# A change to a kernel

A Trainium2 kernel in raw Bass. Each change is traced through the code before it is run; then its result is given, and at the end why.

## The inputs

From the reference program:

~~~python
D_MODEL = 2048
BATCH = 1
SEQ = 256
DEPTH = 1
GRID_W = 64
CTX_LEN = 256
EPS = 1e-6
F32 = jnp.float32
SSD_D_INNER = 2048
SSD_HEADDIM = 64
SSD_HEADS = SSD_D_INNER // SSD_HEADDIM
SSD_GROUPS = 4
SSD_STATE = 128
SSD_CHUNK = 128
SSD_CONV = 5
SSD_GN = SSD_GROUPS * SSD_STATE
SSD_XBC = SSD_D_INNER + 2 * SSD_GN
HY_WIDTH = 2048
HY_ORDER = 2
HY_SHORT = 3
HY_EMB = 33
HY_BANDS = (HY_EMB - 1) // 2
HY_FILTER_HIDDEN = 64
HY_DECAY_TARGET = 1e-2
HY_FAST_DECAY_PCT = 0.3
HY_SLOW_DECAY_PCT = 1.5
N_BRANCH = 2
COL_Z = 0
COL_XBC = COL_Z + SSD_D_INNER
COL_DT = COL_XBC + SSD_XBC
COL_HY = COL_DT + 2 * SSD_HEADS
COL_GATE = COL_HY + (HY_ORDER + 1) * HY_WIDTH
IN_COLS = COL_GATE + N_BRANCH * D_MODEL
MOE_GROUPS = 4
MOE_PER_GROUP = 4
MOE_EXPERTS = MOE_GROUPS * MOE_PER_GROUP
MOE_HIDDEN = 512
MOE_TOPK = 2
kernel_name = 'hybrid_ssd_hyena_hmoe_dit_block'
~~~

The reference program's inputs, by name, type and shape:

~~~text
x: float32 [1, 256, 2048]
c: float32 [1, 2048]
ctx: float32 [1, 256, 2048]
c_ctx: float32 [2048]
ada_w: float32 [1, 2048, 12288]
ada_b: float32 [1, 12288]
norm1_g: float32 [1, 2048]
w_in: float32 [1, 2048, 15424]
ssd_conv_w: float32 [1, 5, 3072]
ssd_conv_b: float32 [1, 3072]
ssd_dt_bias: float32 [1, 2, 32]
ssd_a_log: float32 [1, 2, 32]
ssd_d: float32 [1, 32]
ssd_norm_g: float32 [1, 2048]
w_ssd_out: float32 [1, 2048, 2048]
hy_conv_w: float32 [1, 3, 6144]
hy_conv_b: float32 [1, 6144]
hy_f_w1: float32 [1, 33, 64]
hy_f_b1: float32 [1, 64]
hy_f_freq1: float32 [1, 64]
hy_f_w2: float32 [1, 64, 64]
hy_f_b2: float32 [1, 64]
hy_f_freq2: float32 [1, 64]
hy_f_w3: float32 [1, 64, 8192]
hy_bias: float32 [1, 2, 2048]
w_hy_out: float32 [1, 2048, 2048]
gate_b: float32 [1, 4096]
w_o: float32 [1, 2048, 2048]
norm2_g: float32 [1, 2048]
moe_w_rg: float32 [1, 2048, 4]
moe_b_rg: float32 [1, 4]
moe_w_re: float32 [1, 2048, 16]
moe_b_re: float32 [1, 16]
moe_w_gate: float32 [1, 16, 2048, 512]
moe_w_up: float32 [1, 16, 2048, 512]
moe_w_down: float32 [1, 16, 512, 2048]
final_g: float32 [2048]
~~~

## The kernel

This version passes the check below. Parts that the changes do not touch are left out, as marked.

~~~python
import math
from contextlib import ExitStack
import numpy as np
import concourse.bass as bass
from concourse import mybir
F32 = mybir.dt.float32
F32R = mybir.dt.float32r
ACT = mybir.ActivationFunctionType
ALU = mybir.AluOpType
AX_X = mybir.AxisListType.X
ds = bass.ds
P = 128
D = 2048
L = 256
KT = D // P
TT = L // P
GRID_W = 64
ROWS = L // GRID_W
# ... lines 19 to 34 left out
PADW = GRID_W + 4
XPAD = ROWS * PADW
CPAD = L + 4
# ... lines 38 to 48 left out
def shape_constants():
# ... lines 50 to 57 left out
    decay = np.exp(-t[:, None] * deltas[None, :]).astype(np.float32)
    j = np.arange(P)
    order = [j, j + 1, L - 1 - j, np.where(j == 0, L - 1, L - j)]
    dec = np.stack([decay[o] for o in order], axis=1)
# ... lines 62 to 68 left out
    at = L / 2 - 0.5 - n
# ... lines 70 to 78 left out
    return {"tri": as32(tri.transpose(1, 0, 2)), "feats": as32(feats.T), "decay": as32(dec),
# ... lines 80 to 88 left out
    def at(self, back=0):
# ... lines 90 to 102 left out
class Stream:
# ... lines 104 to 111 left out
    def hi(self, j, a):
        return self.k.w_hi[:, j % HL, :].rearrange("p (a n) -> p a n", a=a)
    def lo(self, j, a):
        return self.k.w_lo[:, j % HL, :].rearrange("p (a n) -> p a n", a=a)
# ... lines 116 to 126 left out
                sp.sem_inc(self.slots_free, 1)
                if j + RAW < per:
                    self.load(sp, j, src(i, j + RAW))
                elif last:
                    self.load(sp, j, following(j + RAW - per))
                else:
                    self.load(sp, j, src(i + 1, j + RAW - per))
        if iters > 1:
            with sp.Fori(0, iters - 1) as i:
                one(i, False)
        one(iters - 1, True)
    def split_hi(self, act, i, per, j):
        self.wait_full(act, i, per, j)
        act.wait_ge(self.w_used, i * per + (j + 1 + self.base))
        act.activation(self.k.w_hi[:, j % HL, :], self.k.raw[:, j % RAW, :], ACT.Copy).then_inc(self.hi_ready, 1)
    def split_lo(self, dve, i, per, j):
        dve.wait_ge(self.hi_ready, i * per + (j + 1 + self.base))
        dve.tensor_tensor(self.k.w_lo[:, j % HL, :], self.k.raw[:, j % RAW, :],
                          self.k.w_hi[:, j % HL, :].bitcast(F32), ALU.subtract).then_inc(self.lo_ready, 1)
def mm3(pe, out, lhs, rhs, start, stop):
    pe.matmul(out, lhs[0], rhs[0], start=start, stop=False)
    pe.matmul(out, lhs[0], rhs[1], start=False, stop=False)
    return pe.matmul(out, lhs[1], rhs[0], start=False, stop=stop)
def build(nc, io, consts):
    ctx = ExitStack()
    with ctx:
        k = Box()
        addr = [(nc.sbuf_base + 63) // 64 * 64]
        end = nc.sbuf_usable_end
        def place(name, shape, dt=F32, at=None):
            size = -(-4 * int(np.prod(shape[1:])) // 32) * 32
            where = addr[0] if at is None else at
            t = nc.alloc_sbuf_tensor_at(name, list(shape), dt, offset=where)
            assert where + size <= end, (name, where + size - end)
            if at is None:
                addr[0] += size
            k.where[name] = (where, where + size)
            return t
        def after(name):
            return k.where[name][1]
        def sem(name):
            return ctx.enter_context(nc.semaphore(name))
        def sems(phase, *names):
            return [sem(f"{phase}_{n}") for n in names]
        k.where = {}
        k.pool_turn = sem("pool_turn")
        k.own = Steps(sem("dve_own"))
        k.psum = [ctx.enter_context(nc.psum_tensor(f"bank{b}", [P, 512], F32)) for b in range(8)]
# ... lines 175 to 182 stand in the diff
        k.modc = place("modc", [P, 2, KT, 2])
        k.cpad = place("cpad", [P, KT, 32])
        k.small = place("small", [P, 64])
        k.hmid = place("hmid", [P, L])
        free = addr[0]
        st = Stream(k, sem)
        def vec(name, tile, of=None):
            c = VEC_AT[name] + tile
            return k.vcol[:, c:c + 1] if of is None else k.vcol[of, c:c + 1]
        ada_w = wview(io["ada_w"][0])
        w_in = wview(io["w_in"][0])
        def ada_src(i, j):
            return ada_w[:, j // 2:j // 2 + 1, ds(i * D + (j % 2) * SUB, SUB)]
        def ada_strips(pe, bank, j, w):
            kt = j // 2
            for n in range(2):
                strip = 2 * (j % 2) + n
                mm = pe.matmul(bank[32 * strip:32 * strip + 32, :], k.cpad[:, kt, :], w[:, 0, n * 512:(n + 1) * 512],
                               start=(kt == 0), stop=(kt == KT - 1))
            return mm
        def col_src(w, c0, cols_per_iter, i, j):
            cb, q = j // 4, j % 4
            return w[:, 4 * q:4 * q + 4, ds(i * cols_per_iter + c0 + cb * 256, 256)]
        def row_src(w, c0, cols_per_iter, i, j):
            cb, q = j // 8, j % 8
            return w[:, 2 * q:2 * q + 2, ds(i * cols_per_iter + c0 + cb * 512, 512)]
        def xbc_src(i, j):
            return col_src(w_in, COL_XBC, 512, i, j)
        def z_src(i, j):
            return row_src(w_in, 0, GC, i, j)
        toks = place("p1_toks", [P, 4, D], at=free)
        mrow = place("p1_mrow", [P, 2, 512], at=after("p1_toks"))
        rows = place("p1_rows", [P, VEC_SLOTS, P], at=after("p1_mrow"))
        junk = place("p1_junk", [P, D], at=k.where["h_lo"][0])
        feats = place("p1_feats", [EMB, 2 * L], at=after("p1_rows"))
        fw1 = place("p1_fw1", [EMB, FILT], at=after("p1_feats"))
        fw2 = place("p1_fw2", [P, FILT], at=after("p1_fw1"))
        fvec = place("p1_fvec", [P, 4], at=after("p1_fw2"))
        farg = place("p1_farg", [P, 2, L], at=after("p1_fvec"))
        full = place("p1_full", [P, 4, 512], at=k.where["p1_toks"][0])
        xt = place("p1_xt", [P, KT, 2 * L], at=k.where["w_hi"][0])
        assert after("p1_xt") <= after("w_lo")
        s = Box()
        (s.in_rows, s.in_c, s.in_tok, s.in_small, s.colT, s.cols, s.cact, s.raw_used, s.mrow, s.mT, s.mod, s.act, s.h1mm, s.h1arg, s.hm, s.tokT, s.xt, s.fulls, s.hi, s.lo, s.norm) = sems(
            "p1", "in_rows", "in_c", "in_tok", "in_small", "colT", "cols", "cact", "raw_used", "mrow", "mT", "mod", "act",
            "h1mm", "h1arg", "hm", "tokT", "xt", "fulls", "hi", "lo", "norm")
        ROT = 1.5 * 2.0 ** 23
        with nc.Block() as block:
# ... lines 231 to 251 left out
            def _(pool):
# ... lines 253 to 257 left out
                for half in range(2):
                    rows_ = slice(half * FILT, (half + 1) * FILT)
                    pool.dma_start(fw2[rows_, :], io["hy_f_w2"][0]).then_inc(s.in_small, 16)
                    for n, name in enumerate(["hy_f_b1", "hy_f_freq1", "hy_f_b2", "hy_f_freq2"]):
# ... lines 262 to 264 left out
            def _(pe):
# ... lines 266 to 301 left out
                for half in range(2):
                    rows_ = slice(half * FILT, (half + 1) * FILT)
# ... lines 304 to 312 left out
            def _(act):
                own = Steps(s.act)
                act.wait_ge(s.cols, 2)
# ... lines 316 to 335 left out
                for kt in range(KT):
                    for v in range(2):
                        ins = act.activation(k.h_hi[:, v, kt, :], xt[:, kt, v * L:(v + 1) * L], ACT.Identity,
                                             bias=k.modc[:, 0, kt, v:v + 1], scale=k.modc[:, 1, kt, v:v + 1])
                    ins.then_inc(s.hi, 1)
            @block.vector
            def _(dve):
                own = k.own
                dve.memset(k.cpad[:], 0.0).then_inc(s.cols, 1)
                dve.wait_ge(s.colT, 1)
                dve.tensor_copy(k.vcol[:, 0:2 * KT], k.psum[4][:, 0:2 * KT]).then_inc(s.cols, 1)
# ... lines 347 to 349 left out
                def sine_argument(bank, b, freq):
                    own.own(dve, dve.tensor_scalar(farg[:, 0, :], bank[:, 0:L], fvec[:, b:b + 1],
# ... lines 352 to 373 left out
                dve.tensor_copy(k.vcol[:, 0:VEC_N], k.psum[4][:, 0:VEC_N]).then_inc(s.cols, 1)
# ... lines 375 to 392 left out
                dve.wait_ge(s.cols, 3)
                dve.wait_ge(s.xt, KT)
                def modulated(kt):
                    if kt >= 4:
                        dve.wait_ge(s.lo, kt - 3)
# ... lines 398 to 402 left out
                for kt in range(KT):
# ... lines 404 to 406 left out
                    dve.wait_ge(s.hi, kt + 1)
                    dve.tensor_tensor(k.h_lo[:, :, kt, :], full[:, kt % 4, :].rearrange("p (v n) -> p v n", v=2),
                                      k.h_hi[:, :, kt, :].bitcast(F32), ALU.subtract).then_inc(s.lo, 1)
# ... lines 410 to 414 left out
        pad = place("p2_pad", [P, 2, XPAD + CPAD], at=after("wdt"))
        acc = place("p2_acc", [P, 2, CH_XC], at=after("p2_pad"))
        s = Box()
        (s.padded, s.conved, s.silud, s.turned, s.tok_copied, s.zeroed,
         s.wdt) = sems(
            "p2", "padded", "conved", "silud", "turned", "tok_copied", "zeroed", "wdt")
        with nc.Block() as block:
# ... lines 422 to 427 left out
            def _(pool):
                pool.memset(pad[:], 0.0).then_inc(s.zeroed, 1)
            @block.tensor
            def _(pe):
                pe.sem_inc(st.w_used, HL)
                pe.sem_inc(s.turned, 4)
                def project(i, p, both):
                    pe.wait_ge(s.padded, i * 4 + 2 * p + 2)
                    n = 512 if both else L
                    for q in range(4):
                        j = 4 * p + q
                        pe.wait_ge(st.lo_ready, i * 8 + j + 1 + st.base)
                        for c in range(2):
                            for kk in range(4):
                                kt = 4 * q + kk
                                w = (st.hi(j, 4)[:, kk, c * P:(c + 1) * P], st.lo(j, 4)[:, kk, c * P:(c + 1) * P])
                                h = ((k.h_hi[:, :, kt, :], k.h_lo[:, :, kt, :]) if both else
                                     (k.h_hi[:, 0, kt, :], k.h_lo[:, 0, kt, :]))
                                mm = mm3(pe, k.psum[2 * p + c][:, 0:n], w, h, kt == 0, kt == KT - 1)
                        mm.then_inc(st.w_used, 1)
                def turn(i, p):
                    pe.wait_ge(s.silud, i * 4 + 2 * p + 4)
                    pe.wait_ge(s.tok_copied, i * 4 + 2 * p + 2)
                    for c in range(2):
# ... lines 452 to 454 left out
                        tr.then_inc(s.turned, 1)
# ... lines 456 to 467 left out
            def _(act):
                act.sem_inc(s.padded, 4)
                act.sem_inc(s.silud, 2)
                act.wait_ge(s.zeroed, 1)
                def copy_out(i, p, both):
                    act.wait_ge(st.w_used, i * 8 + 4 * p + 4 + HL + st.base)
                    act.wait_ge(s.conved, i * 4 + 2 * p + 2)
                    for c in range(2):
                        x = pad[:, c, 0:XPAD].rearrange("p (r n) -> p r n", r=ROWS)[:, :, 2:2 + GRID_W]
                        ins = act.activation(x, k.psum[2 * p + c][:, 0:L].rearrange("p (r n) -> p r n", r=ROWS),
                                             ACT.Copy)
                        if both:
                            ins = act.activation(pad[:, c, XPAD + 2:XPAD + 2 + L], k.psum[2 * p + c][:, L:2 * L],
                                                 ACT.Copy)
                        ins.then_inc(s.padded, 1)
                def silu(i, p, both):
                    act.wait_ge(s.conved, i * 4 + 2 * p + 4)
                    if both:
                        act.wait_ge(s.turned, i * 4 + 2 * p + 2)
                    for c in range(2):
                        dst = k.xbc_act[:, 2 * p + c, :] if both else k.ct[:, 2 * p + c, :]
                        x = acc[:, c, 0:XPAD].rearrange("p (r n) -> p r n", r=ROWS)[:, :, 0:GRID_W]
# ... lines 490 to 517 left out
            def _(dve):
                own = k.own
                dve.sem_inc(s.conved, 2)
                dve.sem_inc(s.tok_copied, 4)
                def conv(i, p, both):
                    dve.wait_ge(s.padded, i * 4 + 2 * p + 6)
# ... lines 524 to 528 left out
                    for c in range(2):
                        own.inc(dve.tensor_scalar(acc[:, c, 0:n], pad[:, c, 0:n], w(VEC_AT["ssd_conv_w"], c),
                                                  w(VEC_AT["ssd_conv_b"], c), ALU.mult, ALU.add))
                    for tap in range(1, CONV):
                        for c in range(2):
                            dve.wait_ge(own.sem, own.at(1))
                            ins = dve.scalar_tensor_tensor(
                                out=acc[:, c, 0:n], in0=pad[:, c, tap:tap + n],
# ... lines 537 to 540 left out
                    dve.sem_inc(s.conved, 2)
                def tokens(i, p):
                    for c in range(2):
                        dve.wait_ge(s.turned, i * 4 + 2 * p + c + 5)
# ... lines 545 to 567 left out
        ch, cl = k.where["h_hi"][0] + 4 * KT * L, k.where["h_lo"][0] + 4 * KT * L
# ... lines 569 to 574 left out
        hi0, lo0 = k.where["w_hi"][0], k.where["w_lo"][0]
# ... lines 576 to 590 left out
        u4 = place("p3_u", [P, 4, 256], at=k.where["p3_xw"][0])
        arow = place("p3_arow", [P, 512], at=k.where["wdt"][0])
# ... lines 593 to 603 left out
        with nc.Block() as block:
# ... lines 605 to 631 left out
            def _(pe):
                pe.wait_ge(s.dt_lo, 1)
                w = (wdt_hi.rearrange("p (kt n) -> p kt n", n=64), wdt_lo.rearrange("p (kt n) -> p kt n", n=64))
                for t in range(4):
                    src, half = t // TT, t % TT
                    for kt in range(KT):
                        h = (k.h_hi[:, src, kt, half * P:(half + 1) * P], k.h_lo[:, src, kt, half * P:(half + 1) * P])
# ... lines 639 to 644 left out
                def total(n, d, *terms):
                    for m, (table, t) in enumerate(terms):
# ... lines 647 to 660 left out
                for d, (first, second) in enumerate(((3, 2), (2, 3))):
# ... lines 662 to 664 left out
                with pe.Fori(0, GROUPS) as g:
                    def ada(part):
                        if part == 0:
                            pe.wait_ge(s.ada_row, g + 1)
                        for j in range(4 * part, 4 * part + 4):
# ... lines 670 to 688 left out
                    for bank, c, state in ((5, 0, h0[:, 0, :]), (6, 0, hin[:, 1, :]), (7, 1, hin[:, 0, :]),
                                           (1, 1, h0[:, 1, :])):
                        mm = pe.matmul(k.psum[bank][:], cgt[:, c * P:(c + 1) * P], state, start=True, stop=True)
# ... lines 692 to 899 left out
        (z.gate, z.yz, z.sq, z.ms, z.root, z.scaled, z.turned, z.full, z.hi, z.lo, z.sig, z.kept, z.kept0) = sems(
            "p4", "gate", "yz", "sq", "ms", "root", "scaled", "turned", "full", "hi", "lo", "sig", "kept", "kept0")
# ... lines 902 to 912 left out
        def hy_src(j):
            i, part, b = j // 24, j % 24 // 8, j % 8
            return w_in[:, 4 * (b % 4):4 * (b % 4) + 4, ds(i * 512 + COL_HY + part * D + (b // 4) * 256, 256)]
# ... lines 916 to 929 left out
        def gated_projection(phase, half, src, following):
# ... lines 931 to 935 left out
            with nc.Block() as block:
# ... lines 937 to 940 left out
                def _(pe):
                    with pe.Fori(0, 8) as i:
                        for j in range(8):
# ... lines 944 to 948 left out
                            for c in range(2):
                                for kk in range(4):
                                    kt = 4 * (j % 4) + kk
                                    a = ((k.h_hi[:, 0, kt, :], k.h_lo[:, 0, kt, :]) if j < 4 else
                                         (k.ys_hi[:, kt, :], k.ys_lo[:, kt, :]))
                                    cols = slice(c * P, (c + 1) * P)
                                    mm = mm3(pe, k.psum[2 * (j // 4) + c][:, 0:L],
                                             (st.hi(j, 4)[:, kk, cols], st.lo(j, 4)[:, kk, cols]), a,
# ... lines 957 to 967 left out
                                    ins = act.activation(
                                        g[:, c, :], k.psum[c][:, 0:L], ACT.Sigmoid,
                                        bias=k.vcol[:, ds(i * 2 + (VEC_AT["gate_b"] + half * KT + c), 1)])
                                ins.then_inc(s.gated, 1)
                @block.vector
                def _(dve):
                    own = k.own
                    dve.sem_inc(s.merged, 1)
                    def merge(i):
                        dve.wait_ge(s.gated, i + 2)
                        dve.wait_ge(st.w_used, i * 8 + 8 + HL + st.base)
                        for c in range(2):
                            dst = (k.merged[:, ds(i * 2 + c, 1), :] if half == 0 else
                                   prod[:, c:c + 1, :])
                            ins = dve.tensor_tensor(dst, k.psum[2 + c][:, 0:L].unsqueeze(1), g[:, c:c + 1, :], ALU.mult)
                        if half == 0:
                            ins.then_inc(s.merged, 1)
                        else:
                            own.own(dve, ins)
                            m = k.merged[:, ds(i * 2, 2), :]
                            dve.tensor_tensor(m, m, prod[:], ALU.add).then_inc(s.merged, 1)
                    for j in range(8):
                        st.split_lo(dve, 0, 8, j)
                    with dve.Fori(1, 8) as i:
                        own.enter(i, half, 1)
                        for j in range(4):
                            st.split_lo(dve, i, 8, j)
                        merge(i - 1)
                        for j in range(4, 8):
                            st.split_lo(dve, i, 8, j)
                        own.leave(8)
                    merge(7)
            st.done += 64
            st.base += 64
        fwd = place("p6_fwd", [P, 4, P], at=ch)
        spec = place("p6_spec", [P, 4, P], at=after("p6_fwd"))
        idft = place("p6_idft", [P, 4, L], at=after("p6_spec"))
        decay = place("p6_decay", [P, 4, 512], at=after("p6_idft"))
        assert after("p6_decay") <= ch + 4 * KT * L
        brow = place("p6_brow", [1, 512], at=k.where["tri"][0] + 4 * P)
        w3 = place("p6_w3", [P, 512], at=k.where["cpad"][0])
        pad = place("p6_pad", [P, 2, XPAD], at=low)
        v = place("p6_v", [P, 4, L], at=after("p6_pad"))
        x1 = place("p6_x1", [P, 4, L], at=after("p6_v"))
        x2 = place("p6_x2", [P, 4, L], at=after("p6_x1"))
        fold = place("p6_fold", [P, 4, 2, P], at=after("p6_x2"))
        tok = place("p6_tok", [P, 2, 512], at=after("p6_fold"))
# ... lines 1015 to 1024 stand in the diff
        LEAD = (CONV - HY_SHORT) // 2
        NB = 31
        def lanes(i):
            return 6 if i < 4 else 7
        with nc.Block() as block:
            @block.sync
            def _(sp):
                st.feed(sp, 1, 192, branch_src, st.lo_ready, lambda j: hyo_src(0, j))
            @block.gpsimd
            def _(pool):
                pool.wait_ge(z.lo, GROUPS)
                pool.memset(pad[:], 0.0).then_inc(s.zeroed, 1)
                def load_filter(n):
                    if n:
                        pool.wait_ge(s.bfly, n)
                    o = n % 2
                    cols = slice((n // 2) * 512, (n // 2) * 512 + 512)
                    for b in range(2):
                        pool.dma_start(w3[b * FILT:(b + 1) * FILT, :], w3_d[:, o, b, cols]).then_inc(s.w3, 16)
                    pool.dma_start(brow[:], io["hy_bias"][0, o:o + 1, cols]).then_inc(s.w3, 16)
                def load_decay(i):
                    pool.dma_start(decay[:], consts["decay"][:, :, i * 512:(i + 1) * 512]).then_inc(s.decay, 16)
                def fold_v(i):
                    pool.wait_ge(s.conved, 6 * i + 2)
                    if i:
                        pool.wait_ge(s.turned, 2 * i)
                    pool.tensor_tensor(fold[:, :, 0, :], v[:, :, 0:P], v[:, :, 255:127:-1], ALU.add)
                    pool.tensor_tensor(fold[:, :, 1, :], v[:, :, 0:P], v[:, :, 255:127:-1],
                                       ALU.subtract).then_inc(s.folded, 1)
                def fold_z(i):
                    pool.wait_ge(s.z2, i + 1)
                    pool.wait_ge(s.turned, 2 * i + 1)
                    pool.tensor_tensor(fold[:, :, 0, :], x1[:, :, 0:P], x1[:, :, 255:127:-1], ALU.add)
                    pool.tensor_tensor(fold[:, :, 1, :], x1[:, :, 0:P], x1[:, :, 255:127:-1],
                                       ALU.subtract).then_inc(s.folded, 1)
                def absolute_sum(n):
                    pool.wait_ge(s.nabs, n + 1)
                    pool.tensor_tensor(ktab[:, 0:2, :], ktab[:, 0:2, :], ktab[:, 2:4, :], ALU.add).then_inc(s.pool, 1)
                    pool.wait_ge(s.pool, n + 1)
                    pool.tensor_tensor(ktab[:, 0, :], ktab[:, 0, :], ktab[:, 1, :], ALU.add).then_inc(s.nadd, 1)
                load_filter(0)
                load_decay(0)
                pool.dma_start(fwd[:], consts["fwd"]).then_inc(s.tables, 16)
                pool.dma_start(spec[:], consts["spec"]).then_inc(s.tables, 16)
                pool.dma_start(idft[:], consts["idft"]).then_inc(s.tables, 16)
                for i in range(5):
                    if i:
# ... lines 1072 to 1082 left out
            def _(pe):
                def z_round(i):
                    if i >= 2:
                        pe.wait_ge(z.gate, i - 1)
                    for j in range(8):
                        n = 8 * i + j
                        pe.wait_ge(st.lo_ready, n + 1 + st.base)
                        for kk in range(2):
                            kt = 2 * j + kk
                            for t in range(TT):
                                tok_ = slice(t * P, (t + 1) * P)
                                mm = mm3(pe, k.psum[4 * (i % 2) + t][:], (k.h_hi[:, 0, kt, tok_], k.h_lo[:, 0, kt, tok_]),
                                         (st.hi(n, 2)[:, kk, :], st.lo(n, 2)[:, kk, :]), kt == 0, kt == KT - 1)
                        mm.then_inc(st.w_used, 1)
                def z_turn(i):
                    pe.wait_ge(z.scaled, i + 1)
                    if i:
                        pe.wait_ge(z.full, i)
                    for c in range(4):
                        for t in range(TT):
                            tr = pe.transpose(k.psum[2 + c // 2][:, (c % 2) * L + t * P:(c % 2) * L + (t + 1) * P],
                                              gz[:, t, c * P:(c + 1) * P], k.ident)
                    tr.then_inc(z.turned, 1)
                def quarter(n, q, banks, a):
                    pe.wait_ge(st.lo_ready, n + 1 + st.base)
                    for c in range(2):
                        for kk in range(4):
                            kt = 4 * q + kk
                            cols = slice(c * P, (c + 1) * P)
                            mm = mm3(pe, k.psum[banks + c][:, 0:L],
                                     (st.hi(n, 4)[:, kk, cols], st.lo(n, 4)[:, kk, cols]),
                                     (a[0][:, kt, :], a[1][:, kt, :]), kt == 0, kt == KT - 1)
                    mm.then_inc(st.w_used, 1)
                def out_slab(n):
                    b, q = out_step(n)
                    if b < 2 and q == 0:
                        pe.wait_ge(z.gate, GROUPS)
                    if b == 2 and q == 0:
                        pe.wait_ge(z.kept0, 1)
                    if b > 2 and q == 0:
                        pe.wait_ge(z.kept, b - 2)
                    if b < 2:
                        pe.wait_ge(z.lo, q + 1)
                    quarter(OUT0 + n, q, 4 + 2 * (b % 2), (k.ys_hi, k.ys_lo))
                z_round(0)
                for i in range(1, GROUPS):
                    z_round(i)
                    z_turn(i - 1)
                pe.wait_ge(z.gate, GROUPS - 1)
                for q in range(4):
                    quarter(GATE0 + q, q, 0, (k.h_hi[:, 0], k.h_lo[:, 0]))
                for n in range(32):
                    out_slab(n)
                    if n == 2:
                        z_turn(GROUPS - 1)
                pe.wait_ge(z.sig, 1)
# ... lines 1139 to 1150 stand in the diff
                                         (st.hi(j, 4)[:, kk, cols], st.lo(j, 4)[:, kk, cols]),
                                         (k.h_hi[:, 0, kt, :], k.h_lo[:, 0, kt, :]), kt == 0, kt == KT - 1)
                        mm.then_inc(st.w_used, 1)
                def filters(n):
                    if n == 0:
                        pe.wait_ge(z.kept, 7)
                    pe.wait_ge(s.w3, 48 * n + 48)
                    if n:
                        pe.wait_ge(s.prod, n)
                    for m in range(4):
                        if m >= 2:
                            pe.wait_ge(s.hmul, 4 * n + m - 1)
                        f = slice((m % 2) * FILT, (m % 2 + 1) * FILT)
                        pe.matmul(k.psum[6 + m % 2][:], k.hmid[f, (m // 2) * P:(m // 2 + 1) * P], w3[f, :],
                                  start=True, stop=True).then_inc(s.hgen, 1)
                def norms(n):
                    pe.wait_ge(s.nadd, n + 1)
                    pe.matmul(k.psum[6][0:1, :], k.ones[:, 0:1], ktab[:, 0, :], start=True, stop=True)
                    for c in range(4):
                        mm = pe.matmul(k.psum[7][:, c:c + 1], ktab[:, 0, c * P:(c + 1) * P], k.ones[:, 0:1],
                                       start=True, stop=True)
                    mm.then_inc(s.nsum, 1)
                def spectrum(n):
                    pe.wait_ge(s.bfly, n + 1)
                    for m in range(4):
                        if m >= 2:
                            pe.wait_ge(s.kcopy, 4 * n + m - 1)
                        pe.matmul(k.psum[6 + m % 2][:], spec[:, m, :], hs[:, m, :], start=True,
                                  stop=True).then_inc(s.kmm, 1)
                def turn(n):
                    pe.wait_ge(s.folded, n + 1)
                    if n % 2 == 0 and n:
                        pe.wait_ge(s.full, n // 2)
                    for part in range(2):
                        for c in range(4):
                            tr = pe.transpose(k.psum[4 + part][:, c * P:(c + 1) * P], fold[:, c, part, :], k.ident)
                    tr.then_inc(s.turned, 1)
                def forward(n):
                    pe.wait_ge(s.tcopied, n + 1)
                    pe.wait_ge(s.kcopy, 4 * n + 4)
                    for m in range(4):
                        mm = pe.matmul(k.psum[4 + m][:], fwd[:, m, :], tok[:, m // 2, :], start=True, stop=True)
                    mm.then_inc(s.umm, 1)
                def inverse(n):
                    pe.wait_ge(s.prod, n + 1)
                    for c in range(4):
                        for f in range(4):
                            mm = pe.matmul(k.psum[4 + c // 2][:, (c % 2) * L:(c % 2 + 1) * L],
# ... lines 1199 to 1224 left out
            def _(act):
                def gate(i):
                    act.wait_ge(st.w_used, 8 * i + 8 + HL + st.base)
                    if i:
                        act.wait_ge(z.turned, i)
# ... lines 1230 to 1241 left out
                def z_highs(i):
                    act.wait_ge(z.full, i + 1)
                    act.activation(k.ys_hi[:, 4 * i:4 * i + 4, :], full4[:], ACT.Copy).then_inc(z.hi, 1)
# ... lines 1245 to 1274 left out
                act.wait_ge(s.zeroed, 1)
                def copy_out(b):
                    act.wait_ge(st.w_used, HY0 + 4 * b + 4 + HL + st.base)
                    if b < 24:
                        if b:
                            act.wait_ge(s.conved, b)
                        for c in range(2):
                            dst = pad[:, c, :].rearrange("p (r n) -> p r n", r=ROWS)[:, :, 2:2 + GRID_W]
                            ins = act.activation(dst, k.psum[2 * (b % 2) + c][:, 0:L]
                                                 .rearrange("p (r n) -> p r n", r=ROWS), ACT.Copy)
                    else:
                        g = b - 24
                        act.wait_ge(s.folded, 7)
# ... lines 1288 to 1293 left out
                    ins.then_inc(s.padded, 1)
# ... lines 1295 to 1301 left out
                def keep_turned(n):
                    act.wait_ge(s.turned, n + 1)
                    if n:
                        act.wait_ge(s.prod, n)
                    for part in range(2):
                        ins = act.activation(tok[:, part, :], k.psum[4 + part][:], ACT.Copy)
                    ins.then_inc(s.tcopied, 1)
                def highs(i):
                    act.wait_ge(s.full, i + 1)
                    act.activation(k.ys_hi[:, 4 * i:4 * i + 4, :], x2[:], ACT.Copy).then_inc(s.hi, 1)
# ... lines 1312 to 1337 left out
            def _(dve):
                own = k.own
                def gated(i):
                    dve.wait_ge(z.gate, i + 1)
                    dve.tensor_tensor(gz[:], gz[:], k.y[:, :, i * GC:(i + 1) * GC], ALU.mult).then_inc(z.yz, 1)
                def norm(i):
                    dve.wait_ge(z.sq, i * 2 + 2)
                    dve.tensor_scalar(nrm[:, 2:4], nrm[:, 0:2], 1.0 / GC, EPS, ALU.mult, ALU.add).then_inc(z.ms, 1)
                    dve.wait_ge(z.root, i + 1)
                    own.own(dve, dve.reciprocal(nrm[:, 6:8], nrm[:, 4:6]))
                    for t in range(TT):
                        ins = dve.tensor_scalar(gz[:, t, :], gz[:, t, :], nrm[:, 6 + t:7 + t], None, ALU.mult)
                    ins.then_inc(z.scaled, 1)
                def z_lows(i):
                    dve.wait_ge(z.turned, i + 1)
                    if i:
                        dve.wait_ge(z.lo, i)
                    for c in range(4):
                        ins = dve.tensor_scalar(full4[:, c, :], k.psum[2 + c // 2][:, (c % 2) * L:(c % 2) * L + L],
                                                vec("ssd_norm_g", 4 * i + c), None, ALU.mult)
                    ins.then_inc(z.full, 1)
                    dve.wait_ge(z.hi, i + 1)
                    dve.tensor_tensor(k.ys_lo[:, 4 * i:4 * i + 4, :], full4[:],
                                      k.ys_hi[:, 4 * i:4 * i + 4, :].bitcast(F32), ALU.subtract).then_inc(z.lo, 1)
                def first_out():
                    dve.wait_ge(z.sig, 1)
                    dve.wait_ge(st.w_used, OUT0 + 7 + HL + st.base)
                    for c in range(2):
                        ins = dve.tensor_tensor(k.merged[:, c, :], k.merged[:, c, :], k.psum[4 + c][:, 0:L], ALU.mult)
                    ins.then_inc(z.kept0, 1)
                for n in range(HY0):
                    st.split_lo(dve, 0, 192, n)
                    i = n // 8
                    if n <= 38:
                        if 2 <= i and n % 8 == 1:
                            z_lows(i - 2)
                        if i and n % 8 == 3:
                            gated(i - 1)
                        if i and n % 8 == 5:
                            norm(i - 1)
                    if n == 41:
                        z_lows(GROUPS - 1)
                    if n == 45:
                        first_out()
                def splits(b):
                    for q in range(4):
                        st.split_lo(dve, 0, 192, HY0 + 4 * b + q)
                def rows_of(a):
                    return a.rearrange("p (r n) -> p r n", r=ROWS)
# ... lines 1387 to 1392 stand in the diff
                        dve.wait_ge(s.folded, 2 * i)
                    if i and part == 2:
                        dve.wait_ge(s.hi, i)
                    tile = i * 4 + part * KT + 2 * half
                    dst = (v, x1, x2)[part]
                    def w(name, c, tap=0):
                        col = VEC_AT[name] + tile + c + tap * 3 * KT
                        return k.vcol[:, col:col + 1]
                    def tap(c, t):
                        return rows_of(pad[:, c, :])[:, :, LEAD + t:LEAD + t + GRID_W]
                    out = [rows_of(dst[:, 2 * half + c, :]) for c in range(2)]
                    for c in range(2):
                        own.inc(dve.tensor_scalar(out[c], tap(c, 0), w("hy_conv_w", c), w("hy_conv_b", c),
                                                  ALU.mult, ALU.add))
                    for t in (1, 2):
                        for c in range(2):
                            dve.wait_ge(own.sem, own.at(1 if t == 1 else 1 - c))
                            ins = dve.scalar_tensor_tensor(out=out[c], in0=tap(c, t), scalar=w("hy_conv_w", c, t),
                                                           in1=out[c], op0=ALU.mult, op1=ALU.add)
                            if t == 1:
                                own.inc(ins)
                    ins.then_inc(s.conved, 1)
                def merge(g):
                    dve.wait_ge(s.padded, 24 + g + 1)
                    m = k.merged[:, 2 * g + 2:2 * g + 4, :]
                    dve.tensor_tensor(m, m, v[:, 2 * (g % 2):2 * (g % 2) + 2, :], ALU.mult).then_inc(s.merged, 1)
                def decayed(n):
                    if n % 2 == 0:
                        dve.wait_ge(s.decay, 16 * (n // 2) + 16)
                    if n:
                        dve.wait_ge(s.vmm, n)
                    for m in range(4):
                        dve.wait_ge(s.hgen, 4 * n + m + 1)
                        dve.tensor_tensor(hs[:, m, :], k.psum[6 + m % 2][:], decay[:, m, :],
                                          ALU.mult).then_inc(s.hmul, 1)
                def inv_norm(n, c):
                    at = 40 + 4 * (n % 2) + c
                    return k.small[:, at:at + 1]
                def taps(n):
                    dve.wait_ge(s.nsum, n + 1)
                    own.inc(dve.tensor_tensor(brow[:], brow[:], k.psum[6][0:1, :], ALU.mult))
                    at = 40 + 4 * (n % 2)
                    own.inc(dve.reciprocal(k.small[:, at:at + 4], k.psum[7][:, 0:4]))
                    dve.wait_ge(own.sem, own.at())
                    own.own(dve, dve.tensor_tensor(hs[0:1, 0, :], hs[0:1, 0, :], brow[:], ALU.add))
                    own.inc(dve.tensor_tensor(ktab[:, 0:2, :], hs[:, 0::2, :], hs[:, 1::2, :], ALU.add))
                    own.own(dve, dve.tensor_tensor(ktab[:, 2:4, :], hs[:, 0::2, :], hs[:, 1::2, :], ALU.subtract))
                    dve.tensor_tensor(hs[:, 0::3, :], ktab[:, 0::2, :], ktab[:, 1::2, :], ALU.add)
# ... lines 1441 to 1474 left out
                def lows(i):
                    dve.wait_ge(s.hi, i + 1)
# ... lines 1477 to 1511 left out
        hh = k.where["h_hi"][0]
# ... lines 1513 to 1520 left out
        (s.in_b, s.hi, s.lo, s.read) = sems(
            "p9", "in_b", "hi", "lo", "read")
        with nc.Block() as block:
# ... lines 1524 to 1527 left out
            def _(pool):
                for n, dst in enumerate((gt1, sh2, sc2, gt2)):
# ... lines 1530 to 1534 left out
            def _(pe):
                with pe.Fori(0, 4) as i:
                    pe.wait_ge(s.read, i + 1)
                    for j in range(8):
                        pe.wait_ge(st.lo_ready, i * 8 + j + 1 + st.base)
                        pe.wait_ge(s.lo, j + 1)
                        for kk in range(2):
                            kt = 2 * j + kk
                            for t in range(TT):
                                tok = slice(t * P, (t + 1) * P)
                                mm = mm3(pe, k.psum[t][:], (k.ys_hi[:, kt, tok], k.ys_lo[:, kt, tok]),
                                         (st.hi(j, 2)[:, kk, :], st.lo(j, 2)[:, kk, :]), kt == 0, kt == KT - 1)
                        mm.then_inc(st.w_used, 1)
            @block.scalar
            def _(act):
                for j in range(8):
                    act.activation(k.ys_hi[:, 2 * j:2 * j + 2, :], k.merged[:, 2 * j:2 * j + 2, :],
                                   ACT.Copy).then_inc(s.hi, 1)
# ... lines 1553 to 1557 left out
            def _(dve):
                own = k.own
                dve.sem_inc(s.read, 1)
                def residual(i):
# ... lines 1562 to 1566 left out
                    for t in range(TT):
                        cols = k.x[:, t, ds(i * 512, 512)]
                        ins = dve.tensor_tensor(cols, cols, tmp9[:, t, :], ALU.add)
                    own.own(dve, ins)
                for j in range(8):
                    dve.wait_ge(s.hi, j + 1)
                    tiles = slice(2 * j, 2 * j + 2)
                    dve.tensor_tensor(k.ys_lo[:, tiles, :], k.merged[:, tiles, :],
                                      k.ys_hi[:, tiles, :].bitcast(F32), ALU.subtract).then_inc(s.lo, 1)
# ... lines 1576 to 1589 left out
        assert after("h2") <= k.where["h_lo"][0] + 4 * 2 * KT * L
# ... lines 1591 to 1597 left out
        assert after("p10_br") <= after("lt_hi") and after("lt_lo") <= k.where["gt2"][0]
# ... lines 1599 to 1603 left out
        r = place("router", [P, TT, 96], at=k.where["cpad"][0])
# ... lines 1605 to 1608 left out
        k.macc = place("macc", [P, TT, D], at=k.where["h2"][0])
        squares = place("squares", [P, TT, D], at=hh)
        lout = place("lout", [P, D], at=k.where["ys_hi"][0])
        fin = place("fin", [P, D], at=k.where["ys_lo"][0])
# ... lines 1613 to 1615 left out
        (s.in_r, s.norm, s.h2, s.turned, s.full, s.hi, s.lo, s.logits, s.pri, s.ract, s.first,
         s.picks, s.picked, s.lt_hi, s.lt_lo, s.back, s.weights) = sems(
            "p10", "in_r", "norm", "h2", "turned", "full", "hi", "lo", "logits", "pri", "ract",
            "first", "picks", "picked", "lt_hi", "lt_lo", "back", "weights")
        (s.silud, s.hid, s.hidt, s.hidt_hi, s.hidt_lo, s.summed, s.lread, s.spread,
         s.added) = sems(
            "p11", "silud", "hid", "hidt", "hidt_hi", "hidt_lo", "summed", "lread",
# ... lines 1623 to 1649 left out
        with nc.Block() as block:
# ... lines 1651 to 1663 left out
            def _(pool):
# ... lines 1665 to 1674 left out
                pool.wait_ge(s.summed, 2 * PER)
                pool.dma_start(fin[:], io["final_g"][0].partition_broadcast(P)).then_inc(s.in_r, 16)
            @block.tensor
            def _(pe):
# ... lines 1679 to 1686 left out
                for kt in range(KT):
# ... lines 1688 to 1691 left out
                    tr.then_inc(s.turned, 1)
# ... lines 1693 to 1713 left out
                tr.then_inc(s.turned, 1)
# ... lines 1715 to 1720 left out
                def acts(e, kt, t):
                    if e < PER:
                        tok = slice(t * P, (t + 1) * P)
                        return k.ys_hi[:, kt, tok], k.ys_lo[:, kt, tok]
                    col = slice((e // PER - 1) * P, e // PER * P)
                    return lt_hi[:, kt, col], lt_lo[:, kt, col]
                def project(e, slab, q, bank):
                    n = slab(e, q)
                    pe.wait_ge(st.lo_ready, n + 1 + st.base)
                    for kk in range(2):
                        kt = 2 * q + kk
                        for t in range(tiles_of(e)):
                            mm = mm3(pe, k.psum[bank + t][:], acts(e, kt, t),
                                     (st.hi(n, 2)[:, kk, :], st.lo(n, 2)[:, kk, :]), kt == 0, kt == KT - 1)
# ... lines 1735 to 1741 left out
                def down(e, half):
                    if e < PER:
                        if e or half:
                            pe.wait_ge(s.summed, 2 * e + half)
                    elif e == PER and half == 0:
                        pe.wait_ge(s.summed, 2 * PER)
# ... lines 1748 to 1750 left out
                    for ft in range(4):
                        n = down_slab(e, half, ft)
                        pe.wait_ge(st.lo_ready, n + 1 + st.base)
                        for c in range(2):
                            w = (st.hi(n, 1)[:, 0, c * 512:(c + 1) * 512], st.lo(n, 1)[:, 0, c * 512:(c + 1) * 512])
                            if e < PER:
                                for t in range(TT):
                                    tok = slice(t * P, (t + 1) * P)
# ... lines 1759 to 1798 left out
            def _(act):
# ... lines 1800 to 1803 left out
                for kt in range(KT):
                    act.wait_ge(s.full, kt + 1)
                    act.activation(k.ys_hi[:, kt, :], full[:, kt % 4, :], ACT.Copy).then_inc(s.hi, 1)
# ... lines 1807 to 1859 left out
            def _(dve):
# ... lines 1861 to 1873 left out
                for kt in range(KT):
                    dve.wait_ge(s.turned, kt + 1)
                    if kt >= 4:
                        dve.wait_ge(s.logits, kt - 3)
                        dve.wait_ge(s.lo, kt - 3)
                    dve.tensor_copy(full[:, kt % 4, :], k.psum[kt % 4][:, 0:L]).then_inc(s.full, 1)
                    dve.wait_ge(s.hi, kt + 1)
                    dve.tensor_tensor(k.ys_lo[:, kt, :], full[:, kt % 4, :], k.ys_hi[:, kt, :].bitcast(F32),
                                      ALU.subtract).then_inc(s.lo, 1)
# ... lines 1883 to 1966 left out
                dve.wait_ge(s.turned, KT + 1)
# ... lines 1968 to 1979 left out
                def hidden_lo(e):
                    dve.wait_ge(s.hidt_hi, e + 1)
                    for t in range(tiles_of(e)):
                        tok = slice(t * P, (t + 1) * P)
# ... lines 1984 to 1986 left out
                def add_up(e, half):
                    dve.wait_ge(st.w_used, down_slab(e, half, 3) + 1 + HL + st.base)
                    if e:
                        dve.wait_ge(s.summed, 2 * e + half - 1)
                    for c in range(2):
                        for t in range(TT):
                            cols = k.macc[:, t, (2 * half + c) * 512:(2 * half + c + 1) * 512]
                            if e:
                                ins = dve.tensor_tensor(cols, k.psum[4 + 2 * c + t][:], cols, ALU.add)
                            else:
                                ins = dve.tensor_copy(cols, k.psum[4 + 2 * c + t][:])
                    ins.then_inc(s.summed, 1)
# ... lines 1999 to 2005 left out
                def add_spread(q, n):
                    for t in range(TT):
                        step = q * 8 + 2 * n + t
                        dve.wait_ge(s.spread, step + 1)
                        if n == 0 and t == 0:
                            dve.wait_ge(s.added, 8 * q) if q else dve.wait_ge(s.summed, 2 * PER)
                        cols = k.macc[:, t, n * 512:(n + 1) * 512]
                        dve.tensor_tensor(cols, k.psum[1 + 2 * t][:], cols, ALU.add).then_inc(s.added, 1)
# ... lines 2014 to 2079 left out
~~~

## The check

Each version is built for the chip and then run in the instruction-level simulator with its race detector on. The run must end, and the outputs must be finite and agree with the reference within bounds. A version can fail by a data race, a semaphore race, a deadlock, NaN or inf, wrong values, a read of memory that it has not written, or a refusal by the build. The simulator fills memory that was never written with NaN and refuses most reads of bytes that still belong to an earlier tile. The race detector takes semaphore waits and drains, with what follows from them, as order. Queue order serves between TensorE's matmuls and transposes, except in the row-tile case below; on another engine it does not order a compute instruction's write after an earlier compute instruction's read, whatever the distance. It also counts as data races, when nothing orders them, two engines on one PSUM bank and 32-partition quadrant, reads included; two matmuls from different row tiles of one tiling mode into one bank and quadrant; and two Pool instructions in which different Q7 cores both read or both write the same 16 partitions, the cores being counted from each operand's start partition. A wait on an engine's compute instruction covers its earlier compute instructions. Most reads of SBUF or PSUM bytes last written under another tensor's name are refused, padding included.

## Change 1, to the kernel above

~~~diff
--- before.py
+++ after.py
@@ -175,8 +175,11 @@
         k.raw = place("raw", [P, RAW, SUB])
         k.w_hi = place("w_hi", [P, HL, SUB], F32R)
         k.w_lo = place("w_lo", [P, HL, SUB], F32R)
-        k.h_hi = place("h_hi", [P, 2, KT, L], F32R)
-        k.h_lo = place("h_lo", [P, 2, KT, L], F32R)
+        h_both = place("h", [P, 2, 2, KT, L], F32R)
+        k.h_hi, k.h_lo = h_both[:, 0], h_both[:, 1]
+        for part, name in enumerate(("h_hi", "h_lo")):
+            start = k.where["h"][0] + part * 4 * 2 * KT * L
+            k.where[name] = (start, start + 4 * 2 * KT * L)
         k.tri = place("tri", [P, 6, P])
         k.ident, k.upper, k.lower, k.below, k.above, k.ones = (k.tri[:, n, :] for n in range(6))
         k.vcol = place("vcol", [P, VEC_SLOTS * P])
@@ -1015,10 +1018,10 @@
         hs = place("p6_hs", [P, 4, 512], at=after("p6_tok"))
         ktab = place("p6_ktab", [P, 4, 512], at=after("p6_hs"))
         s = Box()
-        (s.zeroed, s.tables, s.w3, s.decay, s.padded, s.conved, s.folded, s.turned,
+        (s.zeroed, s.tables, s.w3, s.decay, s.padded, s.summed, s.conved, s.folded, s.turned,
          s.tcopied, s.hgen, s.hmul, s.nabs, s.nadd, s.nsum, s.bfly, s.kmm, s.kcopy, s.umm, s.prod, s.vmm,
          s.z2, s.full, s.hi, s.merged, s.pool) = sems(
-            "p6", "zeroed", "tables", "w3", "decay", "padded", "conved", "folded",
+            "p6", "zeroed", "tables", "w3", "decay", "padded", "summed", "conved", "folded",
             "turned", "tcopied", "hgen", "hmul", "nabs", "nadd", "nsum", "bfly", "kmm", "kcopy", "umm", "prod",
             "vmm", "z2", "full", "hi", "merged", "pool")
         w3_d = io["hy_f_w3"][0].rearrange("f (o b n) -> f o b n", o=2, b=2)
@@ -1139,12 +1142,22 @@
                 pe.wait_ge(s.tables, 48)
                 def project(b):
                     if b >= 2:
+                        pe.wait_ge(s.summed, min(b - 1, 24))
+                    if b > 25:
                         pe.wait_ge(s.padded, b - 1)
                     for q in range(4):
                         j = HY0 + 4 * b + q
                         pe.wait_ge(st.lo_ready, j + 1 + st.base)
                         for c in range(2):
-                            for kk in range(4):
+                            bank = k.psum[2 * (b % 2) + c]
+                            for kk in range(4 if b < 24 else 0):
+                                kt = 4 * q + kk
+                                cols = slice(c * P, (c + 1) * P)
+                                mm = pe.matmul(bank[:], st.hi(j, 4)[:, kk, cols], h_both[:, :, 0, kt, :],
+                                               start=(kt == 0), stop=False)
+                                mm = pe.matmul(bank[:, 0:L], st.lo(j, 4)[:, kk, cols], k.h_hi[:, 0, kt, :],
+                                               start=False, stop=(kt == KT - 1))
+                            for kk in range(0 if b < 24 else 4):
                                 kt = 4 * q + kk
                                 cols = slice(c * P, (c + 1) * P)
                                 mm = mm3(pe, k.psum[2 * (b % 2) + c][:, 0:L],
@@ -1387,6 +1400,11 @@
                 def conv(b):
                     i, part, half = b // 6, b % 6 // 2, b % 2
                     dve.wait_ge(s.padded, b + 1)
+                    for c in range(2):
+                        x = rows_of(pad[:, c, :])[:, :, 2:2 + GRID_W]
+                        ins = dve.tensor_tensor(x, x, rows_of(k.psum[2 * (b % 2) + c][:, L:2 * L]), ALU.add)
+                    ins.then_inc(s.summed, 1)
+                    dve.wait_ge(s.summed, b + 1)
                     if i and part == 0:
                         dve.wait_ge(s.folded, 2 * i - 1)
                     if i and part == 1:
~~~

### Trace

1. Hunks in order.
 - Hunk 1: `k.h_hi` and `k.h_lo` become views `h_both[:, 0]` and `h_both[:, 1]` of one SBUF tensor `h`. `k.where` gets both names by hand.
 - Hunk 2: a new semaphore `s.summed` in the "p6" set, added to both tuples at the same position.
 - Hunk 3: `project(b)` gets a new wait on `s.summed`. For b < 24 it issues a 512-column matmul plus a 256-column one. For b >= 24 it keeps `mm3`. It touches PSUM banks 0 to 3.
 - Hunk 4: `conv(b)` adds bank columns L:2L onto `pad` on VectorE, increments `s.summed` and waits on it.

2. Layout of `h`. One part is 4*2*KT*L = 4*2*16*256 = 32768 bytes, a multiple of 32, and the old pair took 2*32768. The new tensor takes 65536 bytes, so `tri` and everything after keep their addresses. `k.where["h_hi"]` is start..start+32768 and `k.where["h_lo"]` the next 32768, as before. `after(name)` and the overlays `ch`, `cl`, `p1_junk`, `hh` therefore resolve to the same bytes. The `place` call takes a 5-D shape and `np.prod(shape[1:])` handles it.

3. Names. Do any reads now see bytes under another name? Writers such as `act.activation(k.h_hi[:, v, kt, :] ...)` and `dve.tensor_tensor(k.h_lo[:, :, kt, :] ...)` now write under `h`, and all readers but the new wide matmul go through the same two views. `p1_junk` lies on `h_lo` only before those writes, as before. The new read `h_both[:, :, 0, kt, :]` takes part 0 and part 1 at source 0. The p6 overlays `fwd`, `spec`, `idft` and `decay` start at `ch`, which is `h_hi` + 16384, the source 1 half. Source 0 of `h_hi` ends at 16384, so the new pattern misses them. It steps over them with a stride of 2*16*256 = 8192 elements and names none of their bytes. Both source 0 halves are still read in this block by `quarter` and by the old `mm3`, so they hold live data.

4. Operand legality of the wide matmul. Moving operand [P, 2, 256] gives 512 columns; output `bank[:]` is [P, 512] fp32, one 2 KiB bank. The p2 `project` feeds `k.h_hi[:, :, kt, :]` of the same form into 512 columns. The step of 8192 elements is below the 32768 that the Trainium skill's SBUF page gives as failing the 16-bit field, and partitions come from dim 0.

5. Accumulation in b = 0, c = 0. At q = 0, kk = 0, kt = 0 the wide matmul has start=True: bits of bank 0 are cleared and all 512 columns written. The second matmul, start=False on `bank[:, 0:L]`, finds set bits and adds. At kt = 1..15 both add. The next c uses bank 1, so its start does not clear bank 0. After kt = 15, columns 0:256 hold hi*hi + lo*hi, and 256:512 hold hi*lo. That is the three products of `mm3(pe, out, w, h)`. Columns 256:512 never see stop=True. The skill's PSUM page says `last_mm` has no observable effect, so the data is complete. How the builder treats that flag is not printed; nothing shown refuses it.

6. Does the last `mm` still signal correctly? For b < 24 the second comprehension is range(0), so `mm` is the narrow matmul for c = 1; for b >= 24 it is the `mm3` result. Either way one `w_used` increment follows each q, four per b, and `copy_out` waits `HY0 + 4 * b + 4 + HL + st.base`. The counts agree.

7. Bank reuse. b = 2: `min(1, 24)` = 1, so conv(0)'s addition has finished. That addition comes after `dve.wait_ge(s.padded, 1)`, so ACT's read of banks 0 and 1 is finished as well. b = 12: summed >= 11 covers conv(10), the same parity. b = 24: summed >= 23, conv(22), banks 0 and 1. b = 25: summed >= 24, conv(23), banks 2 and 3. b = 26: summed stays at 24 and `b > 25` adds padded >= 25, which is copy_out(24). b = 30: padded >= 29, copy_out(28). Every reader is covered and the highest wait, 24, is reached because conv runs for 24 values of b.

8. ACT against VectorE on one bank. In round b ACT reads columns 0:L and VectorE reads L:2L of the same bank, a collision if concurrent. `dve.wait_ge(s.padded, b + 1)` stands before the VectorE read. ACT's next read of that bank is copy_out(b+2), which waits for project(b+2), which waits for summed >= b+1. Ordered both ways.

9. First use of banks 0 to 3 in p6. Now whole banks are written at b = 0 and 1, which have no summed wait. Banks 0 and 1 last held the gate quarters; `pe.wait_ge(z.sig, 1)` stands before. Banks 2 and 3 held `z_turn`, read by `z_lows`; `out_slab` waits `z.lo` up to q + 1 = 4, after those reads. Closed for all columns.

10. `pad` on VectorE. The addition writes `pad` after the taps of conv(b-1) read it, and queue order does not serve there. The last tap carries `s.conved`, copy_out(b) waits `s.conved, b`, and conv(b) waits padded b + 1: ordered. The taps of conv(b) read what the addition wrote; `s.summed` is on the c = 1 addition and covers c = 0, and the wait for b + 1 stands before the taps. The halo is still the zeros from `pool.memset`. ACT's next write of `pad` waits conved b + 1.

11. Shapes. x is [P, 4, 64] from rows of 68 starting at 2. `rows_of` on 256 PSUM columns gives [P, 4, 64]. One input is in PSUM, the other in SBUF, within the one-PSUM-input rule for VectorE. Output is SBUF fp32.

12. Can the tighter wait form a cycle? `project(b)` now needs the head of conv(b-2) instead of copy_out(b-2), which only needed conv(b-3). The addition stands before the `s.folded` and `s.hi` waits in conv, so of conv(b-2)'s own waits it needs only padded b-1, hence project(b-2) and conv(b-3). `project(b)` already needs splits(b) on VectorE. If conv(b-2) is issued before splits(b), no new dependence arises. The main loops of both engines are left out, so that position is not confirmed; no printed line makes a cycle.

13. Semaphore clarity: `s.summed` has one incrementer, VectorE by 1, and is named `p6_summed`, distinct from `p11_summed`. `own` counts are untouched, since the additions do not use it.

14. Weighing. Arithmetic, bank reuse, same-engine hazards and addresses all close. The riskiest new access is VectorE's read of columns L:2L in a bank that ACT also reads and PE refills; `dve.wait_ge(s.padded, b + 1)` and `pe.wait_ge(s.summed, min(b - 1, 24))` close it. What remains is the unseen interleaving of conv with the filter work, a possible deadlock only. The forecast is that the version passes.

Verdict before the run: it passes the check (chance of passing: 85 in 100).

### Result

The version passed the check. It also gave the right result on a Trainium2 chip.

## Why change 1 passed

A near version read memory that it had not written, or went out of bounds:

~~~text
RuntimeError: Attempt to read data for sbuf tensor h_both_54 (id: 11) accessed memory that's potentially conflicting with
  - h_hi_52 (line 159, 
~~~

From that version to this one:

~~~diff
--- before.py
+++ after.py
@@ -176,7 +176,9 @@
         k.w_hi = place("w_hi", [P, HL, SUB], F32R)
         k.w_lo = place("w_lo", [P, HL, SUB], F32R)
-        k.h_hi = place("h_hi", [P, 2, KT, L], F32R)
-        k.h_lo = place("h_lo", [P, 2, KT, L], F32R)
-        h_both = place("h_both", [P, 2, 2, KT, L], F32R, at=k.where["h_hi"][0])
+        h_both = place("h", [P, 2, 2, KT, L], F32R)
+        k.h_hi, k.h_lo = h_both[:, 0], h_both[:, 1]
+        for part, name in enumerate(("h_hi", "h_lo")):
+            start = k.where["h"][0] + part * 4 * 2 * KT * L
+            k.where[name] = (start, start + 4 * 2 * KT * L)
         k.tri = place("tri", [P, 6, P])
         k.ident, k.upper, k.lower, k.below, k.above, k.ones = (k.tri[:, n, :] for n in range(6))
~~~

The place most exposed is the new wide read `h_both[:, :, 0, kt, :]`, which takes both halves through one tensor. The check's rule decides it: most reads of bytes last written under another tensor's name are refused.

Here `h_both = place("h", ...)` is the only allocation, and `k.h_hi, k.h_lo = h_both[:, 0], h_both[:, 1]` are views of it. Phase 1's writes through `k.h_hi[:, v, kt, :]` and `k.h_lo[:, :, kt, :]` therefore count as writes to the tensor the matmul reads. The hand-made `k.where` entries, 32768 bytes each, keep the later overlays at their old bytes. The p6 tables start at `ch`, 16384 bytes into the `h_hi` half, so the source-0 read misses them.

The near version placed three tensors: `h_hi`, `h_lo`, and `h_both` with `at=k.where["h_hi"][0]`. Same bytes, but written under the first two names and read under the third. Its message says a read for `h_both_54` conflicts with `h_hi_52`. The refused read is likely the wide matmul, since the printed code shows no other read through the whole tensor. The addresses were the same, so the refusal concerns names. The near version's result on a chip is not run.

The trace in hindsight. Step 3 decided it: writers now write under `h` and readers read the same tensor, though step 14 ranked the shared PSUM bank as riskier. Step 3's claim that all readers but the wide matmul use the views rests partly on left-out lines, as do step 7's 24 calls of `conv`, step 9's use of `z.sig`, and step 12's order of `conv` and `splits`. The pass settles step 12's deadlock doubt and step 5's doubt about how the check treats columns 256:512, which no matmul with `stop=True` writes.

To carry over. When a change reads two existing buffers through one wider access pattern, check that their writers write through the same allocated tensor; most reads through a third tensor placed at the same address, of bytes last written under the other names, are refused by this check even though the bytes agree.
